# A change to a kernel

A Trainium2 kernel in Tile. Each change is traced through the code before it is run; then its result is given, and at the end why.

## The inputs

From the reference program:

~~~python
D_MODEL = 1024
BATCH = 1
SEQ = 256
DEPTH = 2
GRID_W = 64
CTX_LEN = 256
RET_HEADS = 4
RET_HD = 128
RET_W = RET_HEADS * RET_HD
RET_CHUNK = 128
RET_GN_EPS = 1e-5
NA_HEADS = 8
NA_HD = 64
NA_W = NA_HEADS * NA_HD
NA_KR_MAX = 8
NA_KC = 16
MIX_W = RET_W + NA_W
IN_W = 4 * RET_W + 3 * NA_W
RWKV_HD = 64
RWKV_HEADS = D_MODEL // RWKV_HD
DECAY_LORA = 64
AAA_LORA = 64
GATE_LORA = 160
RWKV_GN_EPS = 64e-5
FFN_HIDDEN = 2816
N_EXPERTS = 8
TOP_K = 2
EXPERT_HIDDEN = 3584
N_EVEN = (DEPTH + 1) // 2
N_ODD = DEPTH // 2
ROPE_BASE = 10000.0
NORM_EPS = 1e-6
F32 = jnp.float32
kernel_name = 'hybrid_retention_natten_rwkv7_moe_dit'
~~~

## The kernel

This version passes the check below. Parts that the changes do not touch are left out, as marked.

~~~python
from contextlib import ExitStack
import concourse.bass as bass
import concourse.tile as tile
from concourse import mybir
from concourse._compat import with_exitstack
F32 = mybir.dt.float32
F32R = mybir.dt.float32r
BF16 = mybir.dt.bfloat16
I32 = mybir.dt.int32
AF = mybir.ActivationFunctionType
ALU = mybir.AluOpType
AX = mybir.AxisListType
PSUM = bass.MemoryType.PSUM
D = 1024
KC = 8
ADA_PE = (4, 5, 6)
NTOK = 512
# ... lines 18 to 21 left out
CH = 64
# ... lines 23 to 36 left out
    NC_A += _w
_BCOLS = [("perm", 128), ("cos", 256), ("sin", 256)]
BOFF, NC_B = {}, 0
for _n, _w in _BCOLS:
    BOFF[_n] = NC_B
    NC_B += _w
# ... lines 43 to 49 stand in the diff
    def add(self, eng, cost, fn, r=(), w=(), mb=0):
        i, deps = len(self.units), set()
        for x in r:
            deps.add(self.written.get(x))
            self.readers.setdefault(x, set()).add(i)
        for x in w:
            deps.add(self.written.get(x))
# ... lines 57 to 64 stand in the diff
    def run(self):
        units = self.units
        n = len(units)
        after = [[] for _ in range(n)]
        for i, x in enumerate(units):
            for j in x[3]:
# ... lines 71 to 83 left out
        for _ in range(n):
# ... lines 85 to 102 left out
def body(ctx: ExitStack, tc: tile.TileContext, A, out, dbg=None):
    nc = tc.nc
    V, S, G, T = nc.vector, nc.scalar, nc.gpsimd, nc.tensor
# ... lines 106 to 108 left out
    def open_weights(raw, w, **kw):
        wq["raw"], wq["w"] = raw, w
        wq["p"] = wps.enter_context(tc.tile_pool(name="wp", bufs=4, side="right", **kw))
    open_weights(3, 3)
    ps = ctx.enter_context(tc.tile_pool(name="ps", bufs=8, space=PSUM))
    def bank(name="bank"):
        return ps.tile([128, 512], F32, tag="bank", name=name)
# ... lines 116 to 137 left out
    ident = ccol("ident")
# ... lines 139 to 153 left out
    def split(src, shape, tag, eng=None, bufs=None, pool=None, n=None):
# ... lines 155 to 163 left out
        T.matmul(dst, ah, bh, start=start, stop=False)
        T.matmul(dst, ah, bl, start=False, stop=False)
        T.matmul(dst, al, bh, start=False, stop=stop)
# ... lines 167 to 200 left out
        def f():
            fill["n"] += 1
            if fill["n"] % every == 0 and fill["ada"]:
                ada_block(*fill["ada"].pop(0))
# ... lines 205 to 236 left out
        G.tensor_tensor(a, a, mhalf.to_broadcast([128, a.shape[1]]), op=ALU.pow)
# ... lines 238 to 251 left out
        rs = pool.tile([128, NTOK], F32, tag="rs", name="rs", bufs=1)
# ... lines 253 to 256 left out
        rs = rms_rstd(pool, n, ssq)
# ... lines 258 to 262 left out
        his, los = [], []
# ... lines 264 to 295 left out
    with tc.tile_pool(name="st", bufs=1) as wq["rp"]:
# ... lines 297 to 334 left out
        def f(m, b):
            sc = 1.0 if which == 0 else 128.0 ** -0.5
            raw = w1t("rraw")
            d = qk[which, m] = c2t("qk")
            S.activation(raw, b[:, :LAT], AF.Copy, scale=sc)
            S.activation(d[:, LAT:], b[:, LAT:], AF.Copy, scale=sc)
            def rest():
                pb = bank("rope")
                T.matmul(pb[:, :LAT], bcol("perm"), raw, start=True, stop=True)
                t2 = w1t("rt2")
                V.tensor_mul(t2, pb[:, :LAT], bcol("sin"))
                G.tensor_mul(raw, raw, bcol("cos"))
                G.tensor_add(d[:, :LAT], raw, t2)
            return rest
# ... lines 349 to 353 left out
        def f(m, b):
            sq = w2t("nsq")
            d = nqk[which, m] = c2t("nqk")
            S.activation(sq, b, AF.Square)
            def rest():
                sb = bank("nss")
                T.matmul(sb, blkones, sq, start=True, stop=True)
                S.activation(sq, sb, AF.Ln, scale=1.0 / 64, bias=eps6[:, 0:1])
                two.append((sq, d, b))
                if m % 2:
                    for sq2, d2, b2 in two:
                        tc.keep_in_program_order(S.activation(sq2, sq2, AF.Exp, scale=-0.5))
                        V.scalar_tensor_tensor(d2, b2, qnw8 if which == 0 else vcol("knw"), sq2,
                                               op0=ALU.mult, op1=ALU.mult)
                    two.clear()
            return rest
        two = []
        return f
    def tm_linear(name, dst, between=None):
# ... lines 373 to 410 left out
        S.activation(e1, dc[0], AF.Exp, scale=lg[:, h:h + 1])
        S.activation(e2, dc[1], AF.Exp, scale=lg[:, 4 + h:5 + h])
# ... lines 413 to 431 left out
        for seg in range(2):
# ... lines 433 to 439 left out
        sb = bank("S")
# ... lines 441 to 446 left out
        yb, cb2 = bank("yb"), bank("cr")
        for seg in range(2):
# ... lines 449 to 453 left out
        for tt in range(2):
# ... lines 455 to 479 left out
        S.activation(f, yt, AF.Copy, scale=vcol("gnw", h))
# ... lines 481 to 551 left out
        def f(m, b):
            for s in range(n // LAT):
                c = slice(s * LAT, (s + 1) * LAT)
                g = mcol[l, s][:, gate * 8 + m:gate * 8 + m + 1]
                V.scalar_tensor_tensor(xs[s][:, m], b[:, c], g, xs[s][:, m], op0=ALU.mult, op1=ALU.add)
            if ssq:
                return ssq_chunk(ssq[0], ssq[1], m, n)
# ... lines 559 to 579 left out
    for gi, gk in enumerate((8, 8, 6)):
        hid = []
        for j in range(gk):
            pair = []
# ... lines 584 to 601 left out
    pp = pa.enter_context(tc.tile_pool(name="pp", bufs=1, side="right", reuse_waits="tile"))
    open_weights(3, 4, reuse_waits="tile")
    NP, NG = 2, 4
    HR = [slice(0, 64), slice(64, 128)]
    masks = ccol("mask").rearrange("p (z k t) -> p z k t", z=2, k=2)
    l1 = ExitStack()
    q1 = l1.enter_context(tc.tile_pool(name="q1", bufs=1))
    dp = l1.enter_context(tc.tile_pool(name="dp", bufs=1, space=bass.MemoryType.DRAM))
# ... lines 610 to 618 left out
    O_XA, O_TK, O_M, O_SK, O_R, W_CTX, W_LAT = 0, 256, 512, 640, 896, 640, 1152
# ... lines 620 to 622 left out
    dv = [dp.tile([8, 64, 2, NP, 64], F32, name=f"dv{g}") for g in range(NG)]
# ... lines 624 to 633 left out
    def mixed(s, k, n, tag, bufs, pool, eng=None):
# ... lines 635 to 657 left out
    def ev_k(m, b):
# ... lines 659 to 663 left out
        S.activation(kr, b, AF.Copy, scale=vcol("k_k", m))
        S.activation(sq, kr, AF.Square)
        def rest():
            b2 = bank("kss")
# ... lines 668 to 689 left out
        V.scalar_tensor_tensor(x2, x2, 0.5, hv[k], op0=ALU.mult, op1=ALU.subtract)
# ... lines 691 to 720 left out
    xv = [mixed(2, k, NTOK, "xa", 8, pp) for k in range(KC)]
# ... lines 722 to 726 left out
    gp_ = rw.enter_context(tc.tile_pool(name="gp", bufs=1, reuse_waits="tile"))
    bs, pr = ExitStack(), ExitStack()
    rp = pr.enter_context(tc.tile_pool(name="rp", bufs=1, reuse_waits="tile"))
    bp = []
    M = gp_.tile([128, 2, 8, NP, CH], F32, name="M")
    Mt = gp_.tile([128, 2, 8, NP, CH], F32, name="Mt")
    PC = q1.tile([128, 2, 8, KC], F32, name="PC")
    pieces = [(p, z) for p in range(KC) for z in range(2)]
    ch3 = lambda a: a.rearrange("p (c t) -> p c t", t=CH)
    og = xs[1]
    MAP = dict(sa=("rp", [128, 2, NTOK], 3), Y=("rp", [128, 2, NTOK], 2), Lc=("rp", [128, NTOK], 2),
               X0=("rp", [128, NTOK], 2), PR=("rp", [128, LAT], 2), BK=("rp", [128, 8, 2, CH], 2),
               XR=("rp", [128, 1536], 3), bon=("rp", [128, LAT], 2), SK=("rp", [128, 4, 2, CH], 2),
               TK=("rp", [128, 8, 128], 1), vf=("rp", [128, 2, NP, 64], 2),
               Lt=("gp", [128, 8, NP, CH], 1), Ld=("gp", [128, 2, 8, NP, CH], 1), Lo=("gp", [128, 8, NP, 32], 2),
               un=("gp", [128, 32, 32], 1), um=("gp", [128, 32, 32], 1), ut=("gp", [128, 256], 1),
               wt=("gp", [128, 512], 1),
               UV=("bp", [128, 2, 4, 2, 128], 2), rec=("bp", [128, 2, W_LAT], 3), X=("bp", [128, NP * 128], 2),
               rd=("bp", [128, 2, NP, 2, 64], 2), mu=("bp", [128, 3, 2, NP, 2], 1), gw=("bp", [128, 2, NP * 128], 1),
# ... lines 746 to 753 stand in the diff
    def t(b):
        pool, shape, n = MAP[b[0]]
        k = b[0], b[1] % n
        if k not in slots:
            pl = {"rp": rp, "gp": gp_, "wp": wq["p"], "ps": ps}.get(pool) or bp[0]
            slots[k] = pl.tile(shape, F32R if b[0] in ("wh", "wl") else F32, tag="bank" if pool == "ps" else f"{b[0]}{k[1]}",
                               name=f"{b[0]}{k[1]}", **({} if pool == "ps" else {"bufs": 1}))
        return slots[k]
    def values(g):
        raw = new("raw")
        u("SP", .1, lambda: nc.sync.dma_start(t(raw), A["wv"][g]), w=[raw], mb=1)
        wh, wl = [new("wh"), new("wh")], [new("wl"), new("wl")]
        for i in range(2):
            src = lambda i=i: t(raw)[:, i * 1024:(i + 1) * 1024].rearrange("p (k m) -> p k m", k=4)
            u("ACT", .95, lambda i=i, src=src: S.copy(t(wh[i]), src()), r=[raw], w=[wh[i]])
            u("POOL", 2.2, lambda i=i, src=src: G.tensor_sub(t(wl[i]), src(), t(wh[i]).bitcast(F32)), r=[raw, wh[i]],
              w=[wl[i]])
        for t2 in range(2):
            b = new("bg")
            def unit(i, tt, t2=t2, b=b):
                o = (2 * t2 + tt) * 128
                for k in range(4):
                    mm3(t(b)[:, tt * 256:(tt + 1) * 256], xv[4 * i + k][0][:, o:o + 128], xv[4 * i + k][1][:, o:o + 128],
                        t(wh[i])[:, k], t(wl[i])[:, k], i == 0 and k == 0 and tt == 0, i == 1 and k == 3 and tt == 1)
            def out(tt, f, b=b):
# ... lines 779 to 785 stand in the diff
                u("ACT", .07, lambda q=q, f=f: nc.scalar.dma_start(
                    dv[g][2 * q:2 * q + 2].rearrange("c s h a i -> (c s) h a i"), t(f)), r=[f], w=[("dv", g, q)], mb=.13)
    pairY, pairbon = {}, {}
    def decays(i, d):
        p, z = pieces[i]
        sa, Lc, X0, PR = (new(n) for n in ("sa", "Lc", "X0", "PR"))
        sg, al = (*sa, 0), (*sa, 1)
        u("SP", .1, lambda: nc.sync.dma_start(t(sa), dsa[p][z]), w=[sg, al], mb=.52)
        if z == 0:
            Y = pairY[p] = new("Y")
            u("SP", .1, lambda: nc.sync.dma_start(t(Y), dY[p]), w=[Y], mb=.52)
        Y = pairY[p]
        u("DVE", .62, lambda: V.tensor_tensor_scan(t(Lc), ccol("reset"), t(sa)[:, 0], 0.0, op0=ALU.mult, op1=ALU.add),
          r=[sg], w=[Lc])
# ... lines 800 to 805 left out
        u("POOL", 1.22, lambda: G.tensor_sub(t(sa)[:, 0], t(Lc), t(sa)[:, 0]), r=[Lc], w=[sg])
# ... lines 807 to 811 left out
        PI, PA = (Lc, sg) if z == 0 else (sg, Lc)
        tv = lambda a: t(a) if a[0] == "Lc" else t(sa)[:, 0]
# ... lines 814 to 822 left out
    XAv = lambda XR: t(XR)[:, :1024].rearrange("p (c h t) -> p c h t", c=8, h=2)
    Rv = lambda XR: t(XR)[:, 1024:].rearrange("p (c h t) -> p c h t", c=4, h=2)
    def features(i, d):
        p, z = pieces[i]
        X, Y, PI, PA, PR, tv = (d[n] for n in ("X", "Y", "PI", "PA", "PR", "tv"))
        xt = lambda j: t(X[0]) if j == 0 else t(d["sa"])[:, 1]
        BK, XR = d["BK"], d["XR"] = new("BK"), new("XR")
# ... lines 830 to 842 stand in the diff
        if z == 0:
            bon = pairbon[p] = new("bon")
            for h in range(2):
                u("ACT", .3, lambda h=h: S.copy(t(bon)[HR[h]], xt(1 - h)[HR[h], :LAT]), r=[X[1 - h]], w=[(*bon, h)])
        else:
            bon = pairbon[p]
            for h in range(2):
                u("POOL", .7, lambda h=h: G.tensor_add(t(bon)[HR[h]], t(bon)[HR[h]], xt(1 - h)[HR[h], :LAT]),
                  r=[X[1 - h]], w=[(*bon, h)])
            u("DVE", .4, lambda: V.scalar_tensor_tensor(t(bon), t(bon), vcol("r_k", p), rts[p], op0=ALU.mult,
                                                        op1=ALU.mult), r=[("rts", p)], w=[(*bon, 0), (*bon, 1)])
    def products(i, d):
        p, z = pieces[i]
# ... lines 856 to 871 stand in the diff
                        x, o = xa(2 * q + c, h), h * 256 + c * 128
# ... lines 873 to 879 stand in the diff
                for h in range(2):
# ... lines 881 to 898 stand in the diff
                o = slice(h * 64 + z * 32, h * 64 + z * 32 + 32)
                S.copy(t(Lo)[o, :, pl], dst()[o, :, 32:64] if z == 0 else dst()[o, :, 0:32])
# ... lines 901 to 907 stand in the diff
            tb = new("bp3")
# ... lines 909 to 924 stand in the diff
        if z == 1:
            cb, bon = new("bp3"), pairbon[p]
            def bonus():
                for tt in range(2):
                    T.matmul(t(cb)[:, 2 * tt:2 * tt + 2], t(bon)[:, tt * 128:(tt + 1) * 128], blkones[:, 0:128:64],
# ... lines 930 to 938 left out
    def solve(g):
# ... lines 940 to 942 left out
        un, um, ut, wt = (new(n) for n in ("un", "um", "ut", "wt"))
        lds = [(*Ld, 0, pl) for pl in range(NP)] + [(*Ld, 1, pl, q) for pl in range(NP) for q in range(3)]
        for q, o, bl in quads:
# ... lines 946 to 954 left out
        for s in range(31):
            n = 31 - s
            tv = lambda n=n, s=s: t(ut)[:, :n * (s + 1)].rearrange("p (a b) -> p a b", a=n)
            c = .07 + n * (s + 1) / 960
            u("DVE", c, lambda n=n, s=s, tv=tv: V.tensor_mul(
                tv(), t(un)[:, s + 1:, s:s + 1].to_broadcast([128, n, s + 1]),
                t(um)[:, s:s + 1, :s + 1].to_broadcast([128, n, s + 1])), r=[un, um], w=[ut])
            u("DVE", c, lambda s=s, tv=tv: V.tensor_add(t(um)[:, s + 1:, :s + 1], t(um)[:, s + 1:, :s + 1], tv()), r=[ut],
              w=[um])
        u("SP", .1, lambda: nc.sync.dma_start(dM, t(um).rearrange("p a b -> p (a b)")), r=[um], w=[("dM", g)], mb=.52)
        for q, o, bl in quads:
            u("SP", .1, lambda q=q, o=o, bl=bl: nc.sync.dma_start(
                blocks(M[o:o + 32])[:, :, bl * 32:bl * 32 + 32],
                dM[q * 32:(q + 1) * 32].rearrange("u (r t) -> r u t", r=32)), r=[("dM", g)], w=[("M", q)], mb=.13)
        ms = [("M", q) for q in range(4)]
        u("DVE", 2.25, lambda: V.transpose(Mt.rearrange("p z c a t -> p (z c a t)"), M.rearrange("p z c a t -> p (z c a t)")),
          r=ms, w=[("Mt", 0), ("Mt", 1)])
# ... lines 972 to 978 stand in the diff
                        o = (c * NP + pl) * 32
# ... lines 980 to 985 stand in the diff
                        o = (c * NP + pl) * 32
# ... lines 987 to 1002 stand in the diff
                                                              (M if z else Mt)[:, z].rearrange("p c a t -> p c (a t)")),
                  r=[("Mt", 0)] if z == 0 else ms, w=[("dr", g, z, "M")], mb=.52)
    def zdim(a, b):
        return bass.AP(tensor=a.tensor, offset=a.offset, ap=[a.ap[0], [b.offset - a.offset, 2], *a.ap[1:]])
    def cs(z, pl):
        return slice(z * 128 + pl * 64, z * 128 + pl * 64 + 64)
    cix = lambda n: (n % 4, 3 - n % 4)
    zp = [(z, p) for z in range(2) for p in range(NP)]
    units = [(z, p, h) for z in range(2) for p in range(NP) for h in range(2)]
    both = lambda a, h: a[HR[h]].rearrange("p (z a g i) -> p z a g i", z=2, a=NP, g=2)[:, :, :, h]
    z2 = lambda a: a.rearrange("p (z a) -> p z a", z=2)
    YO = ("Yo", 0)
    def recurrence(g):
# ... lines 1016 to 1039 stand in the diff
                        nc.sync.dma_start(t(rec)[:, z, :O_M], drec[g][z][:, c, :O_M])
                        if not seg:
                            nc.sync.dma_start(t(rec)[:, z, O_SK:w], drec[g][z][:, c, O_SK:w])
                    else:
# ... lines 1044 to 1111 stand in the diff
                        q = HR[ci[z] % 2]
                        yv = t(YO)[q, ci[z] // 2, gp].rearrange("p a h i -> p h a i")
                        src = t(yb)[q, :256].rearrange("p (h a i) -> p h a i", h=2, a=NP)
                        if n < 6:
# ... lines 1116 to 1122 stand in the diff
    yw = lambda a: a.rearrange("p t a h i -> p t (a h i)")
    col = lambda a: fl(a).rearrange("p (a b) -> p a b", b=1).to_broadcast([128, 2 * n8, 64])
    def readout(g):
        gp = slice(g * NP, (g + 1) * NP)
        gw, lnt, vt, gs, mu, yn, y2 = (new(n) for n in ("gw", "lnt", "vt", "gs", "mu", "rd", "rd"))
        bpi = [("bp",)]
        u("SP", .1, lambda: nc.sync.dma_start(t(gw), A["g2"].rearrange("p (a d) -> p a d", a=2)[:, :, g * W:(g + 1) * W]),
          r=bpi, w=[gw], mb=.26)
        u("SP", .1, lambda: nc.sync.dma_start(t(lnt).rearrange("p a b h i -> p a (b h i)"), bass.AP(
            tensor=A["lnwb"].tensor, offset=A["lnwb"].offset + g * W, ap=[[0, 128], [D, 2], [1, W]])), r=bpi, w=[lnt], mb=.26)
# ... lines 1133 to 1139 stand in the diff
                    T.matmul(t(gb)[:, pl * LAT:(pl + 1) * LAT], t(gw)[:, i, pl * 128:(pl + 1) * 128], sgg[:, i],
                             start=(i == 0), stop=(i == 1))
        u("PE", 1.8, gate, r=[gw], w=[gb])
        u("ACT", .5, lambda: S.copy(t(gs), t(gb)), w=[gb, gs])
        for k in range(2):
            def bonus(k=k):
# ... lines 1146 to 1150 left out
        mk = lambda j, k: t(mu)[:, j, k].rearrange("p a h -> p (a h)")
        for k in range(2):
            u("DVE", .35, lambda k=k: V.tensor_reduce(mk(0, k), ys(k), axis=AX.X, op=ALU.add),
              r=[("Yc", g, 2 * k), ("Yc", g, 2 * k + 1)], w=[(*mu, 0)])
        u("DVE", .08, lambda: V.tensor_scalar(fl(t(mu)[:, 0]), fl(t(mu)[:, 0]), 1.0 / 64, None, op0=ALU.mult), w=[(*mu, 0)])
        for k in range(2):
            u("DVE", .35, lambda k=k: V.tensor_sub(
                t(yn)[:, k].rearrange("p a h i -> p (a h) i"), ys(k),
                mk(0, k).rearrange("p (a b) -> p a b", b=1).to_broadcast([128, n8, 64])), r=[(*mu, 0)], w=[yn])
        u("ACT", .52, lambda: S.activation(y3(t(y2)), y3(t(yn)), AF.Square), r=[yn], w=[y2])
        u("DVE", .62, lambda: V.tensor_reduce(fl(t(mu)[:, 1]), y3(t(y2)), axis=AX.X, op=ALU.add), r=[y2], w=[(*mu, 1)])
        u("DVE", .08, lambda: V.tensor_scalar(fl(t(mu)[:, 2]), fl(t(mu)[:, 1]), 1.0 / 64, 64e-5, op0=ALU.mult, op1=ALU.add),
          r=[(*mu, 1)], w=[(*mu, 2)])
        u("POOL", 1.6, lambda: rsqrt_small(fl(t(mu)[:, 2])), w=[(*mu, 2)])
        u("DVE", .62, lambda: V.tensor_mul(y3(t(yn)), y3(t(yn)), col(t(mu)[:, 2])), r=[(*mu, 2)], w=[yn])
        for j, op in ((0, ALU.mult), (1, ALU.add)):
            u("DVE", .62, lambda j=j, op=op: V.tensor_tensor(
                yw(t(yn)), yw(t(yn)), t(lnt)[:, j].rearrange("p b h i -> p (b h i)").rearrange(
                    "p (a w) -> p a w", a=1).to_broadcast([128, 2, W]), op=op), r=[lnt], w=[yn])
        for k in range(2):
            def add(k=k):
# ... lines 1172 to 1178 stand in the diff
                    o = pl * LAT + k * 128
                    T.transpose(t(tb)[:, o:o + 128], t(yn)[:, k, pl].rearrange("p h i -> p (h i)"), ident)
        u("PE", .8, turn, r=[yn], w=[tb])
        u("DVE", .62, lambda: V.tensor_mul(og[:, gp].rearrange("p a t -> p (a t)"), t(tb), t(gs)), r=[gs],
          w=[tb, *[("rts", p) for p in range(g * NP, g * NP + NP)]])
    def switch():
        wps.close()
        pa.close()
# ... lines 1187 to 1193 stand in the diff
        gbuf[g] = new("Lt"), new("Ld"), new("Lo")
        for i in range(4 * g, 4 * g + 4):
            d = {}
            decays(i, d)
            features(i, d)
            products(i, d)
# ... lines 1200 to 1271 left out
    def experts(blk):
# ... lines 1273 to 1301 left out
        def up(e, j):
            xh, xl, _ = prepped[e]
# ... lines 1304 to 1316 left out
        def down(e, j):
# ... lines 1318 to 1323 left out
            bv = b[:, :256].rearrange("p (a b) -> p a b", a=2)
# ... lines 1325 to 1328 left out
            yb = ybs[e]
# ... lines 1330 to 1340 left out
        def scatter(e):
            ye, ogT = ybs.pop(e), prepped[e][2]
            for q in range(4):
# ... lines 1344 to 1347 left out
                dst = acc[:, 2 * q:2 * q + 2].rearrange("p a b -> p (a b)")
# ... lines 1349 to 1397 left out
        base, r = i // 64 * 64, i % 64
# ... lines 1399 to 1403 left out
    tt = np.arange(LAT)
# ... lines 1405 to 1495 left out
~~~

## The check

Each version is built for the chip and then run in the instruction-level simulator with its race detector on. The run must end, and the outputs must be finite and agree with the reference within bounds. A version can fail by a data race, a semaphore race, a deadlock, NaN or inf, wrong values, a read of memory that it has not written, or a refusal by the build. The simulator fills memory that was never written with NaN and refuses most reads of bytes that still belong to an earlier tile. Tile gives a tile its slot at its first write; tiles of one tag take their slots in the order in which the code first writes them, while other ready work may be reordered; a deadlock over slots is found when the kernel is built.

## Change 1, to the kernel above

~~~diff
--- before.py
+++ after.py
@@ -43,7 +43,7 @@
 class Plan:
     def __init__(self, bufs):
         self.bufs, self.units, self.count = bufs, [], {}
-        self.written, self.readers, self.users, self.seen = {}, {}, {}, {}
+        self.written, self.readers, self.users = {}, {}, {}
     def new(self, tag):
         n = self.count[tag] = self.count.get(tag, -1) + 1
         return tag, n
@@ -57,8 +57,8 @@
             deps |= self.readers.pop(x, set())
             self.written[x] = i
         for x in (*r, *w):
-            self.seen[x] = 1
             if x[0] in self.bufs:
+                assert self.count[x[0]] - x[1] < self.bufs[x[0]], x
                 deps |= self.users.get((x[0], x[1] - self.bufs[x[0]]), set())
                 self.users.setdefault(x[:2], set()).add(i)
         self.units.append((eng, cost, fn, deps - {i, None}, mb))
@@ -746,8 +746,8 @@
                gs=("bp", [128, 512], 1), lnt=("bp", [128, 2, NP, 2, 64], 1), vt=("bp", [128, 2, 2, NP, 64], 1),
                Yo=("bp", [128, 2, KC, 2, 64], 1),
                raw=("wp", [128, 2048], wq["raw"]), wh=("wp", [128, 4, 256], wq["w"]), wl=("wp", [128, 4, 256], wq["w"]),
-               bp3=("ps", [128, 512], 3), bg=("ps", [128, 512], 2), bxu=("ps", [128, 512], 1),
-               bsn=("ps", [128, 512], 1), by=("ps", [128, 512], 1))
+               bp3=("ps", [128, 512], 2), bg=("ps", [128, 512], 1), bxu=("ps", [128, 512], 2),
+               bsn=("ps", [128, 512], 2), by=("ps", [128, 512], 1))
     pl_ = Plan({k: v[2] for k, v in MAP.items()})
     u, new = pl_.add, pl_.new
     slots = {}
@@ -779,7 +779,7 @@
                 S.copy(t(f), t(b)[:, tt * 256:(tt + 1) * 256].rearrange("p (a h i) -> p h a i", h=2, a=NP))
             for i in range(2):
                 for tt in range(2):
-                    u("PE", 1.5, lambda i=i, tt=tt, f=unit: f(i, tt), r=[wh[i], wl[i], ("xv",)], w=[b])
+                    u("PE", 1.4, lambda i=i, tt=tt, f=unit: f(i, tt), r=[wh[i], wl[i], ("xv",)], w=[b])
             for tt in range(2):
                 f, q = new("vf"), 2 * t2 + tt
                 u("ACT", .35, lambda tt=tt, f=f, out=out: out(tt, f), w=[b, f])
@@ -830,13 +830,13 @@
         for j in range(2):
             u("DVE", .62, lambda j=j: V.tensor_mul(t(BK)[:, :, j], ch3(xt(j)), ch3(tv(PI))), r=[X[j], PI], w=[(*BK, j)])
         for h in range(2):
-            u("POOL", .4, lambda h=h: G.memset(XAv(XR)[HR[1 - h], :, h], 0.0), w=[(*XR, 1 - h, h)])
+            u("POOL", .4, lambda h=h: G.memset(XAv(XR)[HR[1 - h], :, h], 0.0), w=[(*XR, 1 - h, h, q) for q in range(3)])
             if i < 3:
                 u("POOL", .2, lambda h=h: G.memset(Rv(XR)[HR[1 - h], :, h], 0.0), w=[(*XR, "R0", h)])
         for h in range(2):
             e, en = ((V, "DVE"), (G, "POOL"))[h]
             u(en, (.62, 1.22)[h], lambda h=h, e=e: e.tensor_mul(XAv(XR)[HR[h], :, h], ch3(t(Y)[HR[h], h]),
-                                                                ch3(tv(PA)[HR[h]])), r=[Y, PA], w=[(*XR, h, h)])
+                                                                ch3(tv(PA)[HR[h]])), r=[Y, PA], w=[(*XR, h, h, q) for q in range(3)])
         for h in range(2):
             u("DVE", .35, lambda h=h: V.tensor_mul(Rv(XR)[HR[h], :, h], ch3(rts[p])[HR[h]], ch3(t(PR))[HR[h]]),
               r=[PR, ("rts", p)], w=[(*XR, "R", h)])
@@ -856,16 +856,19 @@
         g, pl = p // NP, p % NP
         BK, XR = d["BK"], d["XR"]
         SK, TK = new("SK"), new("TK")
-        bks, xas = [(*BK, 0), (*BK, 1)], [(*XR, a, h) for a in range(2) for h in range(2)]
+        bks = [(*BK, 0), (*BK, 1)]
+        xas = [[(*XR, a, h, q) for a in range(2) for h in range(2)] for q in range(3)]
+        rs = [(*XR, n, h) for n in ("R", "R0") for h in range(2)]
         xa = lambda c, h: XAv(XR)[:, c, h]
         bk2 = lambda c: t(BK)[:, c].rearrange("p a t -> p (a t)")
         mk = lambda k, r, n: masks[r, z, k:k + 1].to_broadcast([r.stop - r.start, n, CH])
         Lt, Ld, Lo = gbuf[g]
         dst = lambda: t(Lt)[:, :, pl] if z == 0 else t(Ld)[:, 1, :, pl]
         di = [((*Lt, pl) if z == 0 else (*Ld, 1, pl)) + (q,) for q in range(3)]
-        bl = [new("bp3") for _ in range(2)]
+        bl = {}
         bv = lambda q: t(bl[q]).rearrange("p (h c a t) -> p h c a t", h=2, c=2, a=2)
         for q in range(2):
+            bl[q] = new("bp3")
             def latent(q=q):
                 for c in range(2):
                     for h in range(2):
@@ -873,7 +876,17 @@
                         T.matmul(t(bl[q])[:, o:o + 128], bk2(2 * q + c),
                                  bass.AP(tensor=x.tensor, offset=x.offset, ap=[x.ap[0], [1024, 2], [1, CH]]),
                                  start=True, stop=True)
-            u("PE", 1.2, latent, r=[*bks, *xas, (*XR, "R", 0), (*XR, "R", 1), (*XR, "R0", 0), (*XR, "R0", 1)], w=[bl[q]])
+            u("PE", .95, latent, r=[*bks, *xas[q], *rs], w=[bl[q]])
+            def copies(q=q):
+                for h in range(2):
+                    S.copy(dst()[HR[h], 2 * q:2 * q + 2], bv(q)[HR[h], h, :, 0])
+            u("ACT", .36, copies, w=[bl[q], di[q]])
+            for h in range(2):
+                c = slice(2 * q, 2 * q + 2)
+                u("DVE", .22, lambda q=q, h=h, c=c: V.tensor_mul(XAv(XR)[HR[1 - h], c, h], bv(q)[HR[1 - h], h, :, 0],
+                                                                 mk(0, HR[1 - h], 2)), w=[bl[q], (*XR, 1 - h, h, q)])
+                u("DVE", .22, lambda q=q, h=h, c=c: V.tensor_mul(t(SK)[:, c, h], bv(q)[:, h, :, 1], mk(1, slice(0, 128), 2)),
+                  w=[bl[q], (*SK, q, h)])
         bx = new("bp3")
         def context():
             for j in range(2):
@@ -881,18 +894,7 @@
                     for c in range(4):
                         o = j * LAT + c * CH
                         T.matmul(t(bx)[HR[h ^ j], o:o + CH], t(BK)[:, 4 + c, h ^ j], xa(4 + c, h), start=True, stop=True)
-        u("PE", 1.2, context, r=[*bks, *xas], w=[bx])
-        for q in range(2):
-            def copies(q=q):
-                for h in range(2):
-                    S.copy(dst()[HR[h], 2 * q:2 * q + 2], bv(q)[HR[h], h, :, 0])
-            u("ACT", .36, copies, w=[bl[q], di[q]])
-            for h in range(2):
-                c = slice(2 * q, 2 * q + 2)
-                u("DVE", .22, lambda q=q, h=h, c=c: V.tensor_mul(XAv(XR)[HR[1 - h], c, h], bv(q)[HR[1 - h], h, :, 0],
-                                                                 mk(0, HR[1 - h], 2)), w=[bl[q], (*XR, 1 - h, h)])
-                u("DVE", .22, lambda q=q, h=h, c=c: V.tensor_mul(t(SK)[:, c, h], bv(q)[:, h, :, 1], mk(1, slice(0, 128), 2)),
-                  w=[bl[q], (*SK, q, h)])
+        u("PE", 1.15, context, r=[*bks, *xas[2]], w=[bx])
         u("ACT", .28, lambda: S.copy(dst()[:, 4:8], t(bx)[:, :LAT].rearrange("p (c t) -> p c t", c=4)), w=[bx, di[2]])
         def off():
             for h in range(2):
@@ -901,7 +903,7 @@
         u("ACT", .64, off, r=di, w=[(*Lo, z, pl)])
         for h in range(2):
             u("DVE", .35, lambda h=h: V.tensor_mul(XAv(XR)[HR[1 - h], 4:8, h], t(bx)[HR[1 - h], LAT:].rearrange(
-                "p (c t) -> p c t", c=4), mk(0, HR[1 - h], 4)), w=[bx, (*XR, 1 - h, h)])
+                "p (c t) -> p c t", c=4), mk(0, HR[1 - h], 4)), w=[bx, (*XR, 1 - h, h, 2)])
         if z == 0:
             u("DVE", .62, lambda: V.transpose(t(Ld)[:, 0, :, pl], dst()), r=di, w=[(*Ld, 0, pl)])
         for q in range(2):
@@ -909,16 +911,16 @@
             def turned(q=q, tb=tb):
                 for c in range(4):
                     T.transpose(t(tb)[:, c * 128:(c + 1) * 128], bk2(4 * q + c), ident)
-            u("PE", .6, turned, r=bks, w=[tb])
+            u("PE", .46, turned, r=bks, w=[tb])
             u("ACT", .5, lambda q=q, tb=tb: S.copy(t(TK)[:, 4 * q:4 * q + 4].rearrange("p c a -> p (c a)"), t(tb)),
               w=[tb, (*TK, q)])
         dr, o = drec[g][z], pl * 128
         u("ACT", .07, lambda: nc.scalar.dma_start(dr[:, :, O_TK + o:O_TK + o + 128], t(TK)), r=[(*TK, 0), (*TK, 1)],
           w=[("dr", g, z, pl, 0)], mb=.52)
         u("SP", .1, lambda: nc.sync.dma_start(dr[:, 0:4, O_R + o:O_R + o + 128], Rv(XR).rearrange("p c h t -> p c (h t)")),
-          r=[(*XR, "R", 0), (*XR, "R", 1), (*XR, "R0", 0), (*XR, "R0", 1)], w=[("dr", g, z, pl, 1)], mb=.26)
+          r=rs, w=[("dr", g, z, pl, 1)], mb=.26)
         u("SP", .1, lambda: nc.sync.dma_start(dr[:, :, O_XA + o:O_XA + o + 128],
-                                              XAv(XR).rearrange("p c h t -> p c (h t)")), r=xas,
+                                              XAv(XR).rearrange("p c h t -> p c (h t)")), r=[x for q in xas for x in q],
           w=[("dr", g, z, pl, 2)], mb=.52)
         u("SP", .1, lambda: nc.sync.dma_start(dr[:, 0:4, O_SK + o:O_SK + o + 128], t(SK).rearrange("p c h t -> p c (h t)")),
           r=[(*SK, q, h) for q in range(2) for h in range(2)], w=[("dr", g, z, pl, 3)], mb=.26)
@@ -972,7 +974,7 @@
         ra, rb = (r2, r1), (r1, r2)
         los = [(*Lo, z, pl) for z in range(2) for pl in range(NP)]
         for z in range(2):
-            b, b2 = new("bg"), new("bg")
+            b = new("bg")
             def first(z=z, b=b):
                 for c in range(8):
                     for pl in range(NP):
@@ -980,6 +982,12 @@
                         for h in range(2):
                             rhs = M[r1[h], 0, c, pl, 0:32] if z == 0 else Mt[r2[h], 1, c, pl, 32:64]
                             T.matmul(t(b)[ra[z][h], o:o + 32], t(Lo)[rb[z][h], c, pl], rhs, start=True, stop=True)
+            u("PE", 1.1, first, r=[*ms, ("Mt", 0), ("Mt", 1), *los], w=[b])
+            def mid(z=z, b=b):
+                for h in range(2):
+                    S.copy(t(wt)[ra[z][h]], t(b)[ra[z][h]])
+            u("ACT", 1.0, mid, w=[b, (*wt, z)])
+            b2 = new("bg")
             def second(z=z, b2=b2):
                 for c in range(8):
                     for pl in range(NP):
@@ -987,16 +995,11 @@
                         for h in range(2):
                             rhs = Mt[r2[h], 0, c, pl, 32:64] if z == 0 else M[r1[h], 1, c, pl, 0:32]
                             T.matmul(t(b2)[rb[z][h], o:o + 32], t(wt)[ra[z][h], o:o + 32], rhs, start=True, stop=True)
-            def mid(z=z, b=b):
-                for h in range(2):
-                    S.copy(t(wt)[ra[z][h]], t(b)[ra[z][h]])
+            u("PE", 1.05, second, r=[*ms, ("Mt", 0), ("Mt", 1), (*wt, z)], w=[b2])
             def back(z=z, b2=b2):
                 for h in range(2):
                     dst = cl(Mt[r1[h], 0])[:, :, 32:64] if z == 0 else cl(M[r2[h], 1])[:, :, 0:32]
                     S.copy(dst, t(b2)[rb[z][h]].rearrange("p (c t) -> p c t", t=32))
-            u("PE", 1.4, first, r=[*ms, ("Mt", 0), ("Mt", 1), *los], w=[b])
-            u("ACT", 1.0, mid, w=[b, (*wt, z)])
-            u("PE", 1.3, second, r=[*ms, ("Mt", 0), ("Mt", 1), (*wt, z)], w=[b2])
             u("ACT", 1.0, back, w=[b2] + ([("Mt", 0)] if z == 0 else ms))
             if g < NG - 1:
                 u("ACT", .07, lambda z=z: nc.scalar.dma_start(drec[g][z][:, :, O_M:O_M + 128],
@@ -1016,24 +1019,23 @@
         gp = slice(g * NP, (g + 1) * NP)
         direct = g == NG - 1
         UVs = {}
+        def load_v(seg):
+            UV = UVs[seg] = new("UV")
+            for z in range(2):
+                for h in range(2):
+                    u("SP", .1, lambda z=z, h=h: nc.sync.dma_start(
+                        t(UV)[HR[1 - h], z, :, h], dv[g][4 * seg:4 * seg + 4, :, h].rearrange("c s a i -> s c (a i)")),
+                      r=[("bp",)] + [("dv", g, 2 * seg + k) for k in range(2)], w=[(*UV, "V", z, h)], mb=.13)
         for n in range(8):
             seg, ci = 1 - n // 4, cix(n)
             w = W_CTX if seg else W_LAT
             if n == 0:
-                UVs[seg] = new("UV")
-                for z in range(2):
-                    for h in range(2):
-                        u("SP", .1, lambda z=z, h=h, seg=seg: nc.sync.dma_start(
-                            t(UVs[seg])[HR[1 - h], z, :, h],
-                            dv[g][4 * seg:4 * seg + 4, :, h].rearrange("c s a i -> s c (a i)")),
-                          r=[("bp",)] + [("dv", g, 2 * seg + k) for k in range(2)], w=[(*UVs[seg], "V", z, h)], mb=.13)
+                load_v(1)
             UV, rec, X = UVs[seg], new("rec"), new("X")
-            vs = [(*UV, "V", z, h) for z in range(2) for h in range(2)]
-            own = lambda n, h: zdim(*[t(UVs[1 - n // 4])[HR[h], z, cix(n)[z], h] for z in range(2)])
-            oi = lambda n: [(*UVs[1 - n // 4], "own", n, h) for h in range(2)]
             if n == 0:
                 for h in range(2):
-                    u("POOL", .4, lambda h=h: G.memset(own(0, h), 0.0), r=[("bp",)], w=[oi(0)[h]])
+                    u("POOL", .4, lambda h=h, UV=UV: G.memset(zdim(t(UV)[HR[h], 0, 0, h], t(UV)[HR[h], 1, 3, h]), 0.0),
+                      r=[("bp",)], w=[(*UV, "own", 0, z, h) for z in range(2)])
             for z in range(2):
                 def load(z=z, rec=rec, w=w, seg=seg, c=4 * seg + ci[z]):
                     if direct:
@@ -1044,68 +1046,66 @@
                         nc.sync.dma_start(t(rec)[:, z, :w], drec[g][z][:, c, :w])
                 u("SP", .1, load, r=[("bp",)] + [("dr", g, z, pl, k) for pl in range(NP) for k in range(4)]
                   + ([] if direct else [("dr", g, z, "M")]), w=[(*rec, z)], mb=w * 512e-6)
-            recs = [(*rec, z) for z in range(2)]
             pair = lambda z, p, UV=UV, ci=ci: t(UV)[:, z, ci[z], :, p * 64:p * 64 + 64]
-            bx = new("bxu")
-            def mm_x(bx=bx, rec=rec, pair=pair):
-                for z, p in zp:
-                    o = (z * NP + p) * 128
-                    T.matmul(t(bx)[:, o:o + 128], t(rec)[:, z, O_XA + p * 128:O_XA + p * 128 + 128], pair(z, p),
-                             start=True, stop=True)
-            u("PE", 1.0, mm_x, r=recs + vs + oi(n), w=[bx])
-            def mm_y(yb, base, first, rec=rec, UV=UV, ci=ci):
-                for h in range(2):
+            own = lambda n, z, h: t(UVs[1 - n // 4])[HR[h], z, cix(n)[z], h]
+            diag = lambda a, h: a[HR[h], :256].rearrange("p (a g i) -> p a g i", a=NP, g=2)[:, :, h]
+            ai = lambda a: a.rearrange("p (a i) -> p a i", a=NP)
+            if n == 3:
+                load_v(0)
+            yb = new("by") if seg == 0 else None
+            for z in range(2):
+                oi, nx = ([(*UVs[1 - k // 4], "own", k, z, h) for h in range(2)] if k < 8 else None for k in (n, n + 1))
+                src = [(*rec, z), *[(*UV, "V", z, h) for h in range(2)], *oi]
+                bx = new("bxu")
+                def mm_x(z=z, bx=bx, rec=rec, pair=pair):
                     for p in range(NP):
-                        for z in range(2):
-                            q, yo, o = HR[ci[z] % 2], (h * NP + p) * 64, base + p * 128 + h * CH
-                            T.matmul(t(yb)[q, yo:yo + 64], t(rec)[:, z, o:o + CH],
-                                     t(UV)[:, z, ci[z], h, p * 64:p * 64 + 64],
+                        T.matmul(t(bx)[:, p * 128:p * 128 + 128], t(rec)[:, z, O_XA + p * 128:O_XA + p * 128 + 128],
+                                 pair(z, p), start=True, stop=True)
+                u("PE", .46, mm_x, r=src, w=[bx])
+                def mm_y(base, first, z=z, yb=yb, rec=rec, UV=UV, c=ci[z]):
+                    for h in range(2):
+                        for p in range(NP):
+                            yo, o = (h * NP + p) * 64, base + p * 128 + h * CH
+                            T.matmul(t(yb)[HR[c % 2], yo:yo + 64], t(rec)[:, z, o:o + CH],
+                                     t(UV)[:, z, c, h, p * 64:p * 64 + 64],
                                      start=first and h == p == 0, stop=not first and h == 1 and p == NP - 1)
-            def mm_s(sb, first, rec=rec, pair=pair):
-                for z, p in zp:
-                    o = (z * NP + p) * 128
-                    T.matmul(t(sb)[:, o:o + 128], ident if first else t(rec)[:, z, O_TK + p * 128:O_TK + p * 128 + 128],
-                             pair(z, p), start=first and (z, p) == zp[0], stop=not first and (z, p) == zp[-1])
-            if n < 7:
-                sb = new("bsn")
-                u("PE", 1.0, lambda sb=sb, f=mm_s: f(sb, True), r=vs + oi(n), w=[sb])
-            if seg == 0:
-                yb = new("by")
-                u("PE", .6, lambda yb=yb, f=mm_y: f(yb, O_R, True), r=recs + vs + oi(n), w=[yb])
-            def take_x(bx=bx, X=X):
-                for h in range(2):
-                    S.copy(t(X)[HR[h]].rearrange("p (z a i) -> p z a i", z=2, a=NP), both(t(bx), h))
-            u("ACT", .54, take_x, w=[bx, X])
-            bu = new("bxu")
-            def mm_u(bu=bu, rec=rec, X=X, seg=seg, ci=ci):
-                for z, p, h in units:
-                    o = O_M + p * CH
-                    m = (M if z else Mt)[HR[h], z, 4 * seg + ci[z], p] if direct else t(rec)[HR[h], z, o:o + CH]
-                    T.matmul(t(bu)[HR[h], cs(z, p)], m, t(X)[HR[h], cs(z, p)], start=True, stop=True)
-            u("PE", .55, mm_u, r=recs + [X] + ([("Mt", 0), *[("M", q) for q in range(4)]] if direct else []), w=[bu])
-            def take_u(bu=bu, n=n, own=own):
-                for h in range(2):
-                    S.copy(own(n, h), z2(t(bu)[HR[h], :256]))
-            u("ACT", .54, take_u, w=[bu, *oi(n)])
-            if n < 7:
-                u("PE", 1.0, lambda sb=sb, f=mm_s: f(sb, False), r=recs + vs + oi(n), w=[sb])
-            if seg == 0:
-                u("PE", .6, lambda yb=yb, f=mm_y: f(yb, O_SK, False), r=recs + vs + oi(n), w=[yb])
-            if n < 7:
-                if n == 3:
-                    UVs[0] = new("UV")
-                    for z in range(2):
+                def mm_s(sb, first, z=z, rec=rec, pair=pair):
+                    for p in range(NP):
+                        o = O_TK + p * 128
+                        T.matmul(t(sb)[:, p * 128:p * 128 + 128], ident if first else t(rec)[:, z, o:o + 128], pair(z, p),
+                                 start=first and p == 0, stop=not first and p == NP - 1)
+                if n < 7:
+                    sb = new("bsn")
+                    u("PE", .46, lambda sb=sb, f=mm_s: f(sb, True), r=src[1:], w=[sb])
+                if seg == 0:
+                    u("PE", .28, lambda f=mm_y: f(O_R, True), r=src, w=[(*yb, z)])
+                def take_x(z=z, bx=bx, X=X, diag=diag, ai=ai):
+                    for h in range(2):
+                        S.copy(ai(t(X)[HR[h], z * 128:z * 128 + 128]), diag(t(bx), h))
+                u("ACT", .34, take_x, w=[bx, (*X, z)])
+                bu = new("bxu")
+                def mm_u(z=z, bu=bu, rec=rec, X=X, seg=seg, c=ci[z]):
+                    for p in range(NP):
                         for h in range(2):
-                            u("SP", .1, lambda z=z, h=h: nc.sync.dma_start(
-                                t(UVs[0])[HR[1 - h], z, :, h], dv[g][0:4, :, h].rearrange("c s a i -> s c (a i)")),
-                              r=[("bp",)] + [("dv", g, k) for k in range(2)], w=[(*UVs[0], "V", z, h)], mb=.13)
-                for h in range(2):
-                    def state(h=h, sb=sb, n=n, seg=seg, ci=ci, own=own):
-                        pc = zdim(*[PC[:, z, 4 * seg + ci[z], gp].rearrange("p (a b) -> p a b", b=1).to_broadcast(
-                            [128, NP, 64]) for z in range(2)])
-                        V.tensor_mul(own(n + 1, h).rearrange("p z (a i) -> p z a i", a=NP), both(t(sb), h), pc[HR[h]])
-                    u("DVE", .35, state, r=[("PC", z, p) for z in range(2) for p in range(g * NP, g * NP + NP)],
-                      w=[sb, oi(n + 1)[h]])
+                            o = O_M + p * CH
+                            m = (M if z else Mt)[HR[h], z, 4 * seg + c, p] if direct else t(rec)[HR[h], z, o:o + CH]
+                            T.matmul(t(bu)[HR[h], p * 64:p * 64 + 64], m, t(X)[HR[h], cs(z, p)], start=True, stop=True)
+                u("PE", .3, mm_u, r=[(*rec, z), (*X, z)] + ([("Mt", 0), *[("M", q) for q in range(4)]] if direct else []),
+                  w=[bu])
+                def take_u(z=z, bu=bu, n=n, own=own):
+                    for h in range(2):
+                        S.copy(own(n, z, h), t(bu)[HR[h], :128])
+                u("ACT", .34, take_u, w=[bu, *oi])
+                if n < 7:
+                    u("PE", .46, lambda sb=sb, f=mm_s: f(sb, False), r=src, w=[sb])
+                if seg == 0:
+                    u("PE", .28, lambda f=mm_y: f(O_SK, False), r=src, w=[(*yb, z)])
+                if n < 7:
+                    for h in range(2):
+                        def state(z=z, h=h, sb=sb, n=n, c=4 * seg + ci[z], own=own, diag=diag, ai=ai):
+                            pc = PC[HR[h], z, c, gp].rearrange("p (a b) -> p a b", b=1).to_broadcast([64, NP, 64])
+                            V.tensor_mul(ai(own(n + 1, z, h)), diag(t(sb), h), pc)
+                        u("DVE", .22, state, r=[("PC", z, p) for p in range(g * NP, g * NP + NP)], w=[sb, nx[h]])
             if seg == 0:
                 for z in range(2):
                     def take_y(z=z, yb=yb, n=n, ci=ci):
@@ -1116,7 +1116,7 @@
                             S.copy(yv, src)
                         else:
                             V.tensor_add(yv, yv, src)
-                    u(*(("ACT", .28) if n < 6 else ("DVE", .35)), take_y, w=[yb, ("Yc", g, ci[z])])
+                    u(*(("ACT", .28) if n < 6 else ("DVE", .35)), take_y, w=[(*yb, z), ("Yc", g, ci[z])])
     W, n8 = NP * 128, 2 * NP
     fl = lambda a: a.rearrange("p t a h -> p (t a h)")
     y3 = lambda a: a.rearrange("p t a h i -> p (t a h) i")
@@ -1133,7 +1133,7 @@
         for k in range(2):
             u("SP", .1, lambda k=k: nc.sync.dma_start(t(vt)[:, k], dv[g][2 * k:2 * k + 2].rearrange(
                 "c s h a i -> (c s) h a i")), r=bpi + [("dv", g, k)], w=[(*vt, k)], mb=.13)
-        gb = new("bg")
+        gb = new("by")
         def gate():
             for pl in range(2):
                 for i in range(2):
@@ -1172,7 +1172,7 @@
                 yv = t(yn)[:, k].rearrange("p a h i -> p h a i")
                 V.tensor_add(yv, yv, t(vt)[:, k])
             u("DVE", .35, add, r=[(*vt, k)], w=[yn])
-        tb = new("bg")
+        tb = new("by")
         def turn():
             for pl in range(NP):
                 for k in range(2):
@@ -1187,7 +1187,7 @@
         bp.append(bs.enter_context(tc.tile_pool(name="bp", bufs=1, side="right", reuse_waits="tile")))
     for g in range(NG):
         values(g)
-    u(None, 0, switch, r=[x for x in pl_.seen if x[0] in MAP and MAP[x[0]][0] == "wp"], w=[("bp",), ("xv",)])
+    u(None, 0, switch, w=[("bp",), ("xv",)])
     gbuf = {}
     G.memset(M, 0.0)
     for g in range(NG):
~~~

### Trace

1. Inventory of the hunks, in order.
 - `Plan`: `seen` goes; an assert `self.count[x[0]] - x[1] < self.bufs[x[0]]` comes.
 - `MAP`: `bp3` 3→2, `bg` 2→1, `bxu` 1→2, `bsn` 1→2, `by` stays 1.
 - `values`, `turned`: a cost figure each.
 - `features`/`products`: XR's XA keys get a third index q in 0..2; `bl[q]` is created inside the loop and its consumers move up before `bx`.
 - `solve`: `b2` is created after `mid`.
 - `recurrence`: split per direction z; `load_v`; new keys `(*X, z)`, `(*yb, z)`, `(*UV,"own",n,z,h)`.
 - `readout`: `gb` and `tb` move from `bg` to `by`.
 - `switch`: loses its `r` list.

2. PSUM total. Old: 3+2+1+1+1 = 8. New: 2+1+2+2+1 = 8. The pool is `bufs=8` with tag `bank`, each tile [128,512] fp32 = 2 KiB per partition, one bank. `t` makes one tile per `(tag, n % bufs)`, and every PSUM tile's first `t()` call sits in its writing matmul or transpose. Eight tiles for eight slots, held as before, so no ninth claim arises from the plan.

3. Does the assert fire on a printed use? `values`: `bg` is created per t2 and used by four PE and two ACT units before the next; `wh` and `wl` take 2 of 2 slots. `products`: `bl[0]`=k, `bl[1]`=k+1, and all uses of each come inside its own trip; `bx`=k+2 is last used by the DVE multiplies before the `tb` loop; each `tb` is used in its trip. `solve`: `b` is finished by `mid` before `b2` is made. `recurrence`: `bx` and `bu` are at most one apart with 2 slots; `sb` is used only in its z trip; `yb` lasts to `take_y`, before the next n. UV ids per group are 2g and 2g+1, distance at most 1 < 2. `readout`: `gb` ends at the `gs` copy, ahead of `tb`. `rd` is drawn twice against 2 slots.
 `YO = ("Yo", 0)` never passes through `new`, so as a unit key it would raise KeyError; the printed units use `("Yc", g, ...)` instead. Lines 930-938, 940-954, 1146-1150 and 1200 on are left out and not judged.

4. `switch` without `r`: may it run before the last use of a `wp` tile? It writes `("xv",)`, so `deps |= self.readers.pop(x, set())` takes every PE unit of `values`, all with `r=[wh[i], wl[i], ("xv",)]`, i = 0 and 1. Those follow every `S.copy` and `tensor_sub`, which follow every raw DMA. The order is equivalent.

5. XR keys. q=0 covers chunks 0-1, q=1 covers 2-3, q=2 covers 4-7. Memset and diagonal products write all three keys. `latent(0)` reads `xa(0..1,h)` plus R at offset +1024, listed as `xas[0]` and `rs`. The DVE overwrite of chunks 0:2 writes `(*XR,1-h,h,0)`, whose readers include `latent(0)`: ordered after it. For q=1 likewise, chunks 2:4. `context` reads chunks 4..7 under `xas[2]`; the `4:8` overwrite carries key 2. No early overwrite touches bytes that `context` reads. The XA DMA reads the flattened twelve keys, so it follows every writer. `R0` keys for i≥3 have no writer, but the slot is i%3 and only the first three tenants need the zeros; nothing else writes those halves.

6. `bp3` with two slots: `bx` takes `bl[0]`'s bank. `context` depends on users of id-2: `latent(0)`, `copies`, four DVE multiplies. All were added earlier, so `users` holds them. `tb(0)` takes `bl[1]`'s bank, `tb(1)` takes `bx`'s. Does any consumer arrive in the plan after the replacement? No; step 3's order covers it.

7. `solve` with one `bg`: `second` waits on users of `b`, that is `first` and `mid`; it reads `(*wt,z)` from `mid` anyway. The order first, mid, second, back is the old add order. For z=1 `first` waits for `back` of z=0. No cycle.

8. `recurrence`, n=0: `load_v(1)` fills `HR[1-h]` for all c; the memset covers `[HR[h],0,0,h]` and `[HR[h],1,3,h]`, matching `cix(0)=(0,3)`, with keys for both z. `pair(z,p)` is [128,2,64], 128 columns. `mm_x` fills `bx` columns 0..255. `diag` splits 256 as a=2, g=2, i=64 and takes g=h, [64,2,64], into `X[HR[h], z*128:+128]`; `mm_u` reads `cs(z,p)`=z*128+p*64, the same bytes. `bu` uses columns p*64, and `take_u` copies 128 columns into `own`, [64,128].
 Is `take_u` late enough? It writes `oi`, whose readers are `mm_x`, the first `mm_s` and the first `mm_y`; the second passes read `oi` and so follow it.

9. `bsn`: the start at p=0 clears the bank's bits over all quadrants; the p=1 first pass finds clear bits and overwrites; pass two adds. The Trainium skill's PSUM page gives exactly this: start clears bits over the bank in the quadrants written. Only two matmuls with `first` per z, so the flag conditions `p == 0` and `p == NP - 1` are right.

10. `by`: both directions share one bank. Would z=1's start wipe z=0's open or finished sum? c is n%4 and 3-n%4, always of opposite parity: n=4 gives 0 and 3, n=5 gives 1 and 2, n=7 gives 3 and 0. So outputs lie in `HR[0]` and `HR[1]`, different quadrants, and the same PSUM page says groups in different quadrants are independent. `take_y` of z=0 may be emitted before z=1's matmuls; Tile orders same-bank accesses of two engines within one tile.

11. `state`: n=3 writes `own(4,...)` in `UVs[0]`; `load_v(0)` runs earlier in that trip, and `nx` for k=4 finds it. At n=7 `nx` is None, guarded by `n < 7`. `pc` is `PC[HR[h],z,c,gp]`, [64,2]→[64,2,64]; one input is PSUM, one SBUF, same start partition. The next trip reads `(*UV,"own",n+1,z,h)`, the same key.
 `src[1:]` drops only `(*rec,z)`, which the first `mm_s` (`ident`) does not touch.

12. Names: `vs`, `recs` and the old `bx` forms have no printed use left; `both`, `zp`, `z2` and `units` are merely unused. `take_y` of n≥6 adds onto `("Yc",g,c)` copied at n=5 or 4: c=2 by n=5 z=1, c=3 by n=4 z=1.

13. `readout` in `by`: `gate` waits for the previous tenant's `take_y`; the next group's `mm_y` waits for the `tb` multiply. The banks' old bits are cleared by each start.

14. Weighing: no fault found in the printed lines. The riskiest access is z=1's start in the shared `yb` bank, closed by `HR[c % 2]` with opposite parities; next is the assert in unseen units. The forecast is a pass.

Verdict before the run: it passes the check (chance of passing: 88 in 100).

### Result

The version passed the check.

## Why change 1 passed

A near version produced NaN or inf:

~~~text
NonfiniteError: bg0_6860 has 34 nonfinite elements, 0.20751953125%
~~~

From that version to this one (the hunks that bear on the fault; 12 others are left out):

~~~diff
--- before.py
+++ after.py
@@ -58,6 +58,6 @@
             self.written[x] = i
         for x in (*r, *w):
-            self.seen[x] = 1
             if x[0] in self.bufs:
+                assert self.count[x[0]] - x[1] < self.bufs[x[0]], x
                 deps |= self.users.get((x[0], x[1] - self.bufs[x[0]]), set())
                 self.users.setdefault(x[:2], set()).add(i)
@@ -864,7 +866,8 @@
         dst = lambda: t(Lt)[:, :, pl] if z == 0 else t(Ld)[:, 1, :, pl]
         di = [((*Lt, pl) if z == 0 else (*Ld, 1, pl)) + (q,) for q in range(3)]
-        bl = [new("bp3") for _ in range(2)]
+        bl = {}
         bv = lambda q: t(bl[q]).rearrange("p (h c a t) -> p h c a t", h=2, c=2, a=2)
         for q in range(2):
+            bl[q] = new("bp3")
             def latent(q=q):
                 for c in range(2):
@@ -874,5 +877,15 @@
                                  bass.AP(tensor=x.tensor, offset=x.offset, ap=[x.ap[0], [1024, 2], [1, CH]]),
                                  start=True, stop=True)
-            u("PE", 1.2, latent, r=[*bks, *xas, (*XR, "R", 0), (*XR, "R", 1), (*XR, "R0", 0), (*XR, "R0", 1)], w=[bl[q]])
+            u("PE", .95, latent, r=[*bks, *xas[q], *rs], w=[bl[q]])
+            def copies(q=q):
+                for h in range(2):
+                    S.copy(dst()[HR[h], 2 * q:2 * q + 2], bv(q)[HR[h], h, :, 0])
+            u("ACT", .36, copies, w=[bl[q], di[q]])
+            for h in range(2):
+                c = slice(2 * q, 2 * q + 2)
+                u("DVE", .22, lambda q=q, h=h, c=c: V.tensor_mul(XAv(XR)[HR[1 - h], c, h], bv(q)[HR[1 - h], h, :, 0],
+                                                                 mk(0, HR[1 - h], 2)), w=[bl[q], (*XR, 1 - h, h, q)])
+                u("DVE", .22, lambda q=q, h=h, c=c: V.tensor_mul(t(SK)[:, c, h], bv(q)[:, h, :, 1], mk(1, slice(0, 128), 2)),
+                  w=[bl[q], (*SK, q, h)])
         bx = new("bp3")
         def context():
@@ -882,16 +895,5 @@
                         o = j * LAT + c * CH
                         T.matmul(t(bx)[HR[h ^ j], o:o + CH], t(BK)[:, 4 + c, h ^ j], xa(4 + c, h), start=True, stop=True)
-        u("PE", 1.2, context, r=[*bks, *xas], w=[bx])
-        for q in range(2):
-            def copies(q=q):
-                for h in range(2):
-                    S.copy(dst()[HR[h], 2 * q:2 * q + 2], bv(q)[HR[h], h, :, 0])
-            u("ACT", .36, copies, w=[bl[q], di[q]])
-            for h in range(2):
-                c = slice(2 * q, 2 * q + 2)
-                u("DVE", .22, lambda q=q, h=h, c=c: V.tensor_mul(XAv(XR)[HR[1 - h], c, h], bv(q)[HR[1 - h], h, :, 0],
-                                                                 mk(0, HR[1 - h], 2)), w=[bl[q], (*XR, 1 - h, h)])
-                u("DVE", .22, lambda q=q, h=h, c=c: V.tensor_mul(t(SK)[:, c, h], bv(q)[:, h, :, 1], mk(1, slice(0, 128), 2)),
-                  w=[bl[q], (*SK, q, h)])
+        u("PE", 1.15, context, r=[*bks, *xas[2]], w=[bx])
         u("ACT", .28, lambda: S.copy(dst()[:, 4:8], t(bx)[:, :LAT].rearrange("p (c t) -> p c t", c=4)), w=[bx, di[2]])
         def off():
@@ -973,5 +975,5 @@
         los = [(*Lo, z, pl) for z in range(2) for pl in range(NP)]
         for z in range(2):
-            b, b2 = new("bg"), new("bg")
+            b = new("bg")
             def first(z=z, b=b):
                 for c in range(8):
@@ -981,4 +983,10 @@
                             rhs = M[r1[h], 0, c, pl, 0:32] if z == 0 else Mt[r2[h], 1, c, pl, 32:64]
                             T.matmul(t(b)[ra[z][h], o:o + 32], t(Lo)[rb[z][h], c, pl], rhs, start=True, stop=True)
+            u("PE", 1.1, first, r=[*ms, ("Mt", 0), ("Mt", 1), *los], w=[b])
+            def mid(z=z, b=b):
+                for h in range(2):
+                    S.copy(t(wt)[ra[z][h]], t(b)[ra[z][h]])
+            u("ACT", 1.0, mid, w=[b, (*wt, z)])
+            b2 = new("bg")
             def second(z=z, b2=b2):
                 for c in range(8):
@@ -988,14 +996,9 @@
                             rhs = Mt[r2[h], 0, c, pl, 32:64] if z == 0 else M[r1[h], 1, c, pl, 0:32]
                             T.matmul(t(b2)[rb[z][h], o:o + 32], t(wt)[ra[z][h], o:o + 32], rhs, start=True, stop=True)
-            def mid(z=z, b=b):
-                for h in range(2):
-                    S.copy(t(wt)[ra[z][h]], t(b)[ra[z][h]])
+            u("PE", 1.05, second, r=[*ms, ("Mt", 0), ("Mt", 1), (*wt, z)], w=[b2])
             def back(z=z, b2=b2):
                 for h in range(2):
                     dst = cl(Mt[r1[h], 0])[:, :, 32:64] if z == 0 else cl(M[r2[h], 1])[:, :, 0:32]
                     S.copy(dst, t(b2)[rb[z][h]].rearrange("p (c t) -> p c t", t=32))
-            u("PE", 1.4, first, r=[*ms, ("Mt", 0), ("Mt", 1), *los], w=[b])
-            u("ACT", 1.0, mid, w=[b, (*wt, z)])
-            u("PE", 1.3, second, r=[*ms, ("Mt", 0), ("Mt", 1), (*wt, z)], w=[b2])
             u("ACT", 1.0, back, w=[b2] + ([("Mt", 0)] if z == 0 else ms))
             if g < NG - 1:
~~~

The riskiest place is `bp3` cut from three banks to two, so that `bx` takes `bl[0]`'s bank. `Plan.add` makes a new tenant wait only for units already in `self.users` when its own unit is added. The version adds `copies` and the four DVE multiplies of `bl[0]` inside the `q` loop, before `context`, so `context` waits for all of them. That rule is in the code.

The near version drew both `bl` first and added `context` before those consumers. With two `bp3` banks (its `MAP` line is not among the differing hunks printed), `context` waited, of that bank's earlier users, for `latent(0)` alone and could overwrite the bank. The multiplies into XR write `(*XR, 1 - h, h)`, which `context` reads through `*xas`, so they had to follow `context` and read the overwritten bank. In the starting kernel three `bp3` banks protected that order.

The message names a `bg` bank. 34 elements are 0.20751953125% of 16384, or 32 × 512, which fits the 512 columns that `mid` or `back` in `solve` reads from one group of 32 partitions. Likely the wrong blocks blew up in the 31-step substitution; the message does not show the path. The `solve` reorder is not the cure: the near version already added first, mid, second, back. The new assert would refuse both old forms (not run): a distance of 2 against 2 for `bp3`, and of 1 against 1 for `bg`.

On a chip. No chip run of this version is shown, and a pass in the simulator leaves that open.

The trace in hindsight. The forecast was right. Step 6 decided it: it listed `latent(0)`, `copies` and four DVE multiplies as earlier users of `bx`'s bank, and of these all but `latent(0)` were missing from that list in the near version. Step 7's note that the add order in `solve` is unchanged stands, so that hunk was not the near version's fault. Step 3 left the assert open in unprinted units, and step 14 ranked it as a risk; the pass shows that it does not fire. Step 14 placed the greatest risk in the shared `yb` bank; the near version failed through `bp3` instead.

To carry over. When a rotating buffer loses a slot in a planner that waits only for users registered so far, check that every consumer of the old tenant is added before the first unit of the tenant that reuses its slot.
